# A change to a kernel

A Trainium2 kernel in Tile for eight cores. Each change is traced through the code before it is run; then its result is given, and at the end why.

## The inputs

From the reference program:

~~~python
D_MODEL = 2048
BATCH = 1
SEQ = 256
DEPTH = 2
N_A = DEPTH // 2
N_B = DEPTH - N_A
A_HEADS = 16
Q_LORA = 512
KV_LORA = 512
NOPE_DIM = 128
ROPE_DIM = 64
V_DIM = 128
ROPE_THETA = 10000.0
B_HEADS = 16
B_HEAD_DIM = 128
D_FF = 4 * D_MODEL
Q_BLOCK = 128
NORM_EPS = 1e-6
kernel_name = "yoco_mla_stickbreaking_trunk"
_drawn_inputs = setup_float32
def setup_float32(seed: int = 0) -> dict:
    key = jax.random.key(0)
    ks = jax.random.split(key, 24)
    f32 = jnp.float32
    def w(k, shape, fan_in):
        return jax.random.normal(k, shape, f32) * (fan_in ** -0.5)
    def gain(k, shape):
        return 1.0 + 0.05 * jax.random.normal(k, shape, f32)
    return {
        "x": jax.random.normal(ks[0], (BATCH, SEQ, D_MODEL), f32),
        "a_pre_g": gain(ks[1], (N_A, D_MODEL)),
        "a_post_g": gain(ks[2], (N_A, D_MODEL)),
        "a_w_dq_dkv": w(ks[3], (N_A, D_MODEL, Q_LORA + KV_LORA + ROPE_DIM), D_MODEL),
        "a_q_norm_g": gain(ks[4], (N_A, Q_LORA)),
        "a_kv_norm_g": gain(ks[5], (N_A, KV_LORA)),
        "a_w_uq": w(ks[6], (N_A, Q_LORA, A_HEADS * (NOPE_DIM + ROPE_DIM)), Q_LORA),
        "a_w_ukv": w(ks[7], (N_A, KV_LORA, A_HEADS * (NOPE_DIM + V_DIM)), KV_LORA),
        "a_w_o": w(ks[8], (N_A, A_HEADS * V_DIM, D_MODEL), A_HEADS * V_DIM),
        "kv_norm_g": gain(ks[9], (D_MODEL,)),
        "w_kv_shared": w(ks[10], (D_MODEL, 2 * B_HEADS * B_HEAD_DIM), D_MODEL),
        "b_pre_g": gain(ks[11], (N_B, D_MODEL)),
        "b_post_g": gain(ks[12], (N_B, D_MODEL)),
        "b_w_q": w(ks[13], (N_B, D_MODEL, B_HEADS * B_HEAD_DIM), D_MODEL),
        "b_w_o": w(ks[14], (N_B, B_HEADS * B_HEAD_DIM, D_MODEL), B_HEADS * B_HEAD_DIM),
        "mlp_pre_g": gain(ks[15], (DEPTH, D_MODEL)),
        "mlp_post_g": gain(ks[16], (DEPTH, D_MODEL)),
        "mlp_w_up": w(ks[17], (DEPTH, D_MODEL, D_FF), D_MODEL),
        "mlp_w_down": w(ks[18], (DEPTH, D_FF, D_MODEL), D_FF),
    }
def setup_float32(seed=0):
    import zlib
    import numpy as np
    out = dict(_drawn_inputs(seed))
    spreads = {}
    factors = {'b_pre_g': 6.251}
    for name, (base, spread) in spreads.items():
        noise = np.random.default_rng([zlib.crc32(name.encode()), seed]).standard_normal(out[name].shape)
        drawn = base * np.exp(spread * noise) if base else spread * noise
        out[name] = __import__('jax').numpy.asarray(drawn.astype(out[name].dtype))
    for name, factor in factors.items():
        out[name] = (out[name] * factor).astype(out[name].dtype)
    return out
def setup_inputs():
    return {k: jnp.asarray(v).astype(jnp.bfloat16) for k, v in setup_float32(0).items()}
~~~

## The kernel

This version passes the check below.

~~~python
import numpy as np
import ml_dtypes
import concourse.bass as bass
import concourse.tile as tile
from concourse import mybir
BF = mybir.dt.bfloat16
F32 = mybir.dt.float32
ACT = mybir.ActivationFunctionType
ALU = mybir.AluOpType
AX = mybir.AxisListType
ALL8 = ("core_a", "core_b", "hbm")
EPS = 1e-6
D = 2048
NC_ = 16
NEG = -1.0e30
def input_shard_spec():
    return {
        "a_pre_g": (None, ALL8),
        "a_w_dq_dkv": (None, ALL8, None),
        "a_w_uq": (None, None, ALL8),
        "a_w_ukv": (None, None, ALL8),
        "a_w_o": (None, ALL8, None),
        "b_w_q": (None, None, ALL8),
        "b_w_o": (None, ALL8, None),
        "mlp_w_up": (None, None, ALL8),
        "mlp_w_down": (None, ALL8, None),
    }
def _tables():
    p = np.arange(128)
    ident = np.eye(128, dtype=np.float32)
    ones = np.ones((128, 128), np.float32)
    causal_kq = np.where(p[:, None] > p[None, :], NEG, 0.0)
    causal_qk = np.where(p[None, :] > p[:, None], NEG, 0.0)
    strict_kq = np.where(p[:, None] >= p[None, :], NEG, 0.0)
    sel = (p[:, None] % 16 == np.arange(16)[None, :]).astype(np.float32)
    own = (p[:, None] // 8 == np.arange(16)[None, :]).astype(np.float32)
    tb = np.concatenate([ident, ones, causal_kq, causal_qk, strict_kq, sel, own], axis=1).astype(ml_dtypes.bfloat16)
    pos = np.arange(256, dtype=np.float32)
    inv = (10000.0 ** (-np.arange(0, 64, 2, dtype=np.float32) / 64)).astype(np.float32)
    ang = (pos[:, None] * inv[None, :]).astype(np.float32)
    c, s = np.cos(ang).T, np.sin(ang).T
    cos = np.concatenate([c, c, c, c], axis=0)
    sin = np.concatenate([-s, s, -s, s], axis=0)
    suffix = np.where(p[:, None] > p[None, :], -1.0, 0.0)
    tf = np.concatenate([cos, sin, suffix], axis=1).astype(np.float32)
    rope = np.stack([cos[0:64], sin[0:64]], axis=0).reshape(2, 64, 2, 8, 16)
    rope = rope.transpose(3, 1, 2, 0, 4).reshape(512, 64).astype(np.float32)
    return tb, tf, rope
class _Pinned:
    def __init__(self, tc, eng):
        self.tc, self.eng, self.last, self.on = tc, eng, None, False
    def __getattr__(self, name):
        f = getattr(self.eng, name)
        def call(*a, **k):
            i = f(*a, **k)
            if self.on and self.last is not None:
                self.tc.add_manual_dep(i.ins, self.last.ins.name,
                                       mybir.DependencyInfo(mybir.DependencyClass.NoSync, mybir.DependencyReason.DATA),
                                       reason="issue order")
            if hasattr(i, "ins"):
                self.last = i
            return i
        return call
def kernel(tc, ins, outs):
    nc = tc.nc
    ins = {k: v[:] for k, v in ins.items()}
    out = outs[0][0]
    V, A, T, P, SY = _Pinned(tc, nc.vector), _Pinned(tc, nc.scalar), nc.tensor, nc.gpsimd, nc.sync
    def pinned(fn, *a):
        V.on = A.on = True
        r = fn(*a)
        V.on = A.on = False
        return r
    tb_np, tf_np, to_np = _tables()
    to_d = nc.inline_tensor(to_np, name="tbl_o")
    tb_d = nc.inline_tensor(tb_np, name="tbl_b")
    tf_d = nc.inline_tensor(tf_np, name="tbl_f")
    pid = SY.partition_id()
    import contextlib
    es = contextlib.ExitStack()
    with es:
        cst = es.enter_context(tc.sbuf_pool(name="cst", bufs=1))
        wk = es.enter_context(tc.sbuf_pool(name="wk", bufs=2))
        wp = es.enter_context(tc.sbuf_pool(name="wp", bufs=8))
        ea_es = contextlib.ExitStack()
        ea = ea_es.enter_context(tc.sbuf_pool(name="ea", bufs=1))
        pb = es.enter_context(tc.psum_pool(name="pb", bufs=6))
        py = es.enter_context(tc.psum_pool(name="py", bufs=1))
        def ps(dt=F32, cols=512):
            return pb.tile([128, cols], dt, tag="big", name="psb")
        def w_(shape, dt, tag, bufs=None):
            return wk.tile(shape, dt, tag=tag, name=tag, **({"bufs": bufs} if bufs else {}))
        A.preload_act_table_set("natural_log_exp_and_others")
        recent = []
        win = [3]
        def ld(dst, src):
            i = SY.dma_start(out=dst, in_=src)
            window = win[0]
            if len(recent) >= window:
                tc.add_manual_dep(i.ins, recent[-window].ins.name,
                                  mybir.DependencyInfo(mybir.DependencyClass.Sync, mybir.DependencyReason.DATA),
                                  reason="load window")
            recent.append(i)
        def ldw(dst, src, n):
            m = dst.shape[1] // n
            for i in range(n):
                ld(dst[:, m * i:m * i + m], src[:, m * i:m * i + m])
        rows = lambda ap: ap.rearrange("(c p) -> c p", p=128)
        kpf = lambda ap: ap.rearrange("(c p) f -> p c f", p=128)
        x2 = ins["x"][0]
        dq = ins["a_w_dq_dkv"][0]
        tb = cst.tile([128, tb_np.shape[1]], BF, name="tb")
        ident, ones, m_kq, m_qk, m_st, sel, own = (
            tb[:, 0:128], tb[:, 128:256], tb[:, 256:384], tb[:, 384:512], tb[:, 512:640], tb[:, 640:656], tb[:, 656:672])
        g0r = ea.tile([10, 128], BF, name="g0r")
        g1r = ea.tile([128, 128], BF, name="g1r")
        A.dma_start(out=tb[:], in_=tb_d[:, :])
        A.dma_start(out=g0r[0:2, :], in_=rows(ins["a_pre_g"].flatten()))
        tf = cst.tile([128, 640], F32, name="tf")
        cosT, sinT, sufF = tf[:, 0:256], tf[:, 256:512], tf[:, 512:640]
        cf = cst.tile([128, 3, 128], F32, name="cf")
        nonesF, onesF, identF = cf[:, 0, :], cf[:, 1, :], cf[:, 2, :]
        jk = ea.tile([128, 128], BF, name="jk")
        P.memset(jk[:], 0.25)
        P.memset(nonesF, -1.0)
        P.memset(onesF, 1.0)
        xs = [ea.tile([128, 256], BF, name=f"x{h}") for h in range(2)]
        wd = ea.tile([128, 2, 1088], BF, name="wd")
        xo = ea.tile([32, D], BF, name="xo")
        for h in range(2):
            ld(xs[h][:], x2[128 * h:128 * h + 128, bass.ds(pid * 256, 256)])
        for j in range(2):
            ld(wd[:, j, :], dq[128 * j:128 * j + 128, :])
        for h in range(2):
            ld(xo[16 * h:16 * h + 16, :], x2[bass.ds(pid * 16 + 128 * h, 16), :])
        ropeO = ea.tile([64, 2, 2, 16], F32, name="ropeO")
        ld(ropeO[:].rearrange("p h e t -> p (h e t)"), to_d[bass.ds(pid * 64, 64), :])
        wuq = ea.tile([128, 4, 384], BF, name="wuq")
        ld(wuq[:], kpf(ins["a_w_uq"][0]))
        wukv = ea.tile([128, 4, 2, 256], BF, name="wukv")
        ldw(wukv[:].rearrange("p c h f -> p c (h f)"), kpf(ins["a_w_ukv"][0]), 2)
        ld(tf[:, 0:512], tf_d[:, 0:512])
        A.dma_start(out=g0r[2:6, :], in_=rows(ins["a_q_norm_g"].flatten()))
        A.dma_start(out=g0r[6:10, :], in_=rows(ins["a_kv_norm_g"].flatten()))
        P.dma_start(out=g1r[0:16, :], in_=rows(ins["a_post_g"].flatten()))
        P.dma_start(out=g1r[16:48, :], in_=rows(ins["mlp_pre_g"].flatten()))
        P.dma_start(out=g1r[48:80, :], in_=rows(ins["mlp_post_g"].flatten()))
        P.dma_start(out=g1r[80:96, :], in_=rows(ins["kv_norm_g"].flatten()))
        P.dma_start(out=g1r[96:112, :], in_=rows(ins["b_pre_g"].flatten()))
        P.dma_start(out=g1r[112:128, :], in_=rows(ins["b_post_g"].flatten()))
        wo = [None, None]
        def load_wo(i, pool):
            wo[i] = pool.tile([128, 2, D], BF, name=f"wo{i}")
            src = (ins["a_w_o"] if i == 0 else ins["b_w_o"])[0]
            for j in range(2):
                for k in range(2):
                    ld(wo[i][:, k, 1024 * j:1024 * j + 1024], src[128 * k:128 * k + 128, 1024 * j:1024 * j + 1024])
        load_wo(0, ea)
        ld(sufF, tf_d[:, 512:640])
        up, dn = [[], []], [[], []]
        def load_mlp(l, extra=(), mid=None):
            extra = list(extra)
            for i in range(4):
                t = extra.pop(0) if extra else wp.tile([128, 4096], BF, tag="mw", name=f"up{l}{i}")
                tv = t[:].rearrange("p (c f) -> p c f", c=16)
                ldw(tv, kpf(ins["mlp_w_up"][l][:, 256 * i:256 * i + 256]), 4)
                up[l].append(tv)
            if mid:
                mid()
            for i in range(4):
                t = extra.pop(0) if extra else wp.tile([128, 4096], BF, tag="mw", name=f"dn{l}{i}")
                dn[l].append(t[:].rearrange("p (k f) -> p k f", k=2))
            for j in range(2):
                for i in range(4):
                    src = ins["mlp_w_down"][l][256 * i:256 * i + 256, :].rearrange("(k p) f -> p k f", p=128)
                    for k in range(2):
                        ld(dn[l][i][:, k, 1024 * j:1024 * j + 1024], src[:, k, 1024 * j:1024 * j + 1024])
        load_mlp(0, mid=lambda: win.__setitem__(0, 4))
        lat = [cst.tile([128, 8, 144], BF, name=f"lat{h}") for h in range(2)]
        rsb = [[cst.tile([128, 1024], BF, name=f"rs{h}{j}") for j in range(2)] for h in range(2)]
        agb = [cst.tile([128, 8, 256], BF, name=f"ag{h}") for h in range(2)]
        sgb = [cst.tile([128, 8, 16], F32, name=f"sg{h}") for h in range(2)]
        fin = agb
        hres = [cst.tile([128, 16, 16], F32, name=f"h{h}") for h in range(2)]
        hgn = [cst.tile([128, 16, 16], F32, name=f"hg{h}") for h in range(2)]
        epsc = cst.tile([128, 1], F32, name="epsc")
        V.memset(epsc[:], EPS)
        kr = cst.tile([128, 2, 256], BF, name="kr")
        V.memset(kr[:], 0.0)
        g = cst.tile([128, 152], F32, name="g")
        gg = cst.tile([128, 4, 16], F32, name="gg")
        xT = [ea.tile([128, 2, 128], BF, name=f"xT{h}") for h in range(2)]
        evx = ea.tile([128, 2, 16], F32, name="evx")
        rx = ea.tile([128, 2, 16], F32, name="rx")
        wqr = ea.tile([128, 4, 2, 64], BF, name="wqr")
        wqx = ea.tile([128, 4, 2, 64], BF, name="wqx")
        qT = cst.tile([128, 2, 256], BF, name="qT")
        qr = cst.tile([128, 256], BF, name="qr")
        kT = cst.tile([128, 2, 256], BF, name="kT")
        vt = [cst.tile([128, 2, 128], BF, name=f"v{h}") for h in range(2)]
        oT = [cst.tile([128, 2, 128], BF, name=f"oT{h}") for h in range(2)]
        ev2 = [cst.tile([128, 16], F32, name=f"ev2{h}") for h in range(2)]
        hid = [cst.tile([128, 8, 128], BF, name=f"hid{h}") for h in range(2)]
        shared = [t[:] for t in lat + rsb[0] + rsb[1] + agb + sgb]
        cc = es.enter_context(tc.collective(replica_groups=[list(range(8))], shared_outs=shared, sems=38))
        slot = iter(cc.sems)
        def send(dst, src, **pat):
            s = next(slot)
            inc = cc.remote_dma_broadcast_einops(dst, src, remote_sem=s, **pat)
            cc.wait_inc(s, inc, acquire=[dst])
        es.enter_context(tc.manual_schedule(engines={mybir.EngineType.PE, mybir.EngineType.SP}))
        gv = lambda i: g[:, 16 * i:16 * i + 16]
        g_apost, g_mpre, g_mpost, g_kvn, g_bpre, g_bpost = (
            gv(0), [gv(1), gv(2)], [gv(3), gv(4)], gv(5), gv(6), gv(7))
        g_apre, g_lat = g[:, 128:130], g[:, 130:138]
        def bct(ap, n=16):
            return ap.unsqueeze(2).to_broadcast([128, ap.shape[1], n])
        def b1(ap, n=2):
            return ap.unsqueeze(1).to_broadcast([128, n, ap.shape[1]])
        def rstd(dst, src, scale, shape, bias=None):
            ln = w_(shape, F32, "ln")
            A.activation(ln[:], src, ACT.Ln, scale=scale, bias=bias[:] if bias is not None else 0.0)
            A.activation(dst, ln[:], ACT.Exp, scale=-0.5)
        ab = lambda ap, a=2: ap.rearrange("p (a b) -> p a b", a=a)
        fl = lambda ap: ap.rearrange("p a b -> p (a b)")
        def e_(shape, dt, tag):
            return ea.tile(shape, dt, tag=tag, name=tag)
        def spin(n):
            pj = ps()
            for _ in range(n):
                T.matmul(pj[:, 0:128], lhsT=jk[:], rhs=jk[:], start=True, stop=True)
        def gains0():
            pg = ps(BF, 32)
            T.transpose(pg[:, 0:10], g0r[:], ident[0:10, 0:10])
            V.tensor_copy(g[:, 128:138], pg[:, 0:10])
        def gains1():
            pg = ps(BF, 128)
            T.transpose(pg[:], g1r[:], ident)
            V.tensor_copy(g[:, 0:128], pg[:])
            V.tensor_tensor(gg[:, 0, :], g_apost, g_mpre[0], ALU.mult)
            V.tensor_tensor(gg[:, 1, :], g_bpost, g_mpre[1], ALU.mult)
        def x_tr(h):
            p_ = ps(BF, 256)
            for j in range(2):
                T.transpose(p_[:, 128 * j:128 * j + 128], xs[h][:, 128 * j:128 * j + 128], ident)
            V.tensor_tensor(xT[h][:], ab(p_[:]), bct(g_apre, 128), ALU.mult)
        def latent(h):
            ls = e_([128, 1088], BF, f"ls{h}")
            pp = [ps() for _ in range(3)]
            for i, (c0, c1) in enumerate(((0, 512), (512, 1024), (1024, 1088))):
                for j in range(2):
                    T.matmul(pp[i][:, 0:c1 - c0], lhsT=xT[h][:, j, :], rhs=wd[:, j, c0:c1], start=j == 0, stop=j == 1)
                if i == 1:
                    V.tensor_copy(ls[:, c0:c1], pp[i][:, 0:c1 - c0])
                else:
                    A.activation(ls[:, c0:c1], pp[i][:, 0:c1 - c0], ACT.Copy)
            a2a = dict(rearrange="R (S t) f -> S (R t) f", sizes={"t": 16})
            send(rsb[h][0][:], ls[:, 0:1024], **a2a)
            send(rsb[h][1][:, 0:64], ls[:, 1024:1088], **a2a)
        def x_stat():
            pst = py.tile([128, 32], F32, tag="st", name="pst")
            for h in range(2):
                sq = w_([128, 16, 16], BF, "sq")
                A.activation(sq[:], hres[h][:], ACT.Square)
                for c in range(16):
                    T.matmul(pst[:, 16 * h:16 * h + 16], lhsT=ones, rhs=sq[:, c, :], start=c == 0, stop=c == 15)
            vx = e_([128, 2, 16], F32, "vx")
            V.tensor_scalar(fl(vx[:]), pst[:], 1.0 / D, EPS, ALU.mult, ALU.add)
            V.tensor_scalar(fl(evx[:]), fl(vx[:]), EPS, None, ALU.mult)
            rstd(fl(rx[:]), fl(vx[:]), 1.0, [128, 32])
        def lat_post(h):
            pyl = py.tile([128, 16, 16], F32, tag="y", name="pyt")
            for c in range(8):
                T.matmul(pyl[:, c, :], lhsT=rsb[h][0][:, 128 * c:128 * c + 128], rhs=sel, start=True, stop=True)
            sq = e_([128, 8, 16], BF, f"sql{h}")
            A.activation(sq[:], pyl[:, 0:8, :], ACT.Square)
            t1 = e_([128, 8, 16], F32, f"t1l{h}")
            V.tensor_tensor(t1[:], pyl[:, 0:8, :], bct(g_lat), ALU.mult)
            T.matmul(pyl[0:64, 8, :], lhsT=rsb[h][1][:, 0:64], rhs=sel, start=True, stop=True)
            lb = e_([128, 9, 16], BF, f"lb{h}")
            kw = e_([64, 2, 16], F32, f"kw{h}")
            V.tensor_tensor(kw[:, 0, :], pyl[0:64, 8, :], rx[0:64, h, :], ALU.mult)
            V.tensor_copy(kw[0:32, 1, :], kw[32:64, 0, :])
            V.tensor_copy(kw[32:64, 1, :], kw[0:32, 0, :])
            V.tensor_tensor(kw[:], kw[:], ropeO[:, h], ALU.mult)
            V.tensor_tensor(lb[0:64, 8, :], kw[:, 0, :], kw[:, 1, :], ALU.add)
            V.tensor_copy(lb[64:128, 8, :], lb[0:64, 8, :])
            yield
            pst = py.tile([128, 32], F32, tag="st", name="pst")
            for j in range(2):
                for c in range(4):
                    T.matmul(pst[:, 16 * j:16 * j + 16], lhsT=ones, rhs=sq[:, 4 * j + c, :], start=c == 0, stop=c == 3)
            ms = e_([128, 2, 16], F32, f"msl{h}")
            V.scalar_tensor_tensor(ms[:], ab(pst[:]), 1.0 / 512, b1(evx[:, h, :]), ALU.mult, ALU.add)
            sc = e_([128, 2, 16], F32, f"scl{h}")
            rstd(fl(sc[:]), fl(ms[:]), 1.0, [128, 32])
            V.tensor_tensor(lb[:, 0:8, :].rearrange("p (j c) t -> p j c t", j=2), t1[:].rearrange("p (j c) t -> p j c t", j=2),
                            sc[:].unsqueeze(2).to_broadcast([128, 2, 4, 16]), ALU.mult)
            send(lat[h][:], fl(lb[:]), repeat="R p f -> S p R f")
        def prep_uq():
            w4 = wuq[:].rearrange("p c (h f) -> p c h f", h=2)
            V.tensor_copy(wqr[:], w4[:, :, :, 128:192])
            V.tensor_copy(wqx[:, :, :, 0:32], w4[:, :, :, 160:192])
            V.tensor_copy(wqx[:, :, :, 32:64], w4[:, :, :, 128:160])
        def prep_xo():
            po = ps(BF, 512)
            for c in range(16):
                T.transpose(po[:, 32 * c:32 * c + 32], xo[:, 128 * c:128 * c + 128], ident[0:32, 0:32])
            pv = po[:].rearrange("p (c h t) -> p c h t", c=16, h=2)
            for h in range(2):
                V.tensor_copy(hres[h][:], pv[:, :, h, :])
        def prep_hg():
            for h in range(2):
                P.tensor_tensor(hgn[h][:], hres[h][:], bct(g_mpre[0]), ALU.mult)
        def qkv_a(h):
            tk = slice(128 * h, 128 * h + 128)
            lv4 = lat[h][:].rearrange("p r (c t) -> p r c t", c=9)
            lr = lambda c: lv4[:, :, c, :]
            pq = ps()
            for j in range(2):
                for c in range(4):
                    T.matmul(r8(pq[:, 128 * j:128 * j + 128]), lhsT=wuq[:, c, 192 * j:192 * j + 128], rhs=lr(c), start=c == 0, stop=c == 3)
            A.activation(qT[:, :, tk], ab(pq[:, 0:256]), ACT.Copy)
            pr = ps()
            for j, w in enumerate((wqr, wqx)):
                for c in range(4):
                    T.matmul(r8(pr[:, 128 * j:128 * j + 128]), lhsT=fl(w[:, c, :, :]), rhs=lr(c), start=c == 0, stop=c == 3)
            for j in range(2):
                q = slice(64 * j, 64 * j + 64)
                P.tensor_copy(r8(kr[q, j, tk]), lv4[q, :, 8, :])
            cs = e_([128, 2, 128], F32, f"csq{h}")
            V.tensor_tensor(cs[:, 0, :], cosT[:, tk], pr[:, 0:128], ALU.mult)
            V.tensor_tensor(cs[:, 1, :], sinT[:, tk], pr[:, 128:256], ALU.mult)
            V.tensor_tensor(qr[:, tk], cs[:, 0, :], cs[:, 1, :], ALU.add)
            yield
            pk = ps()
            for j in range(2):
                for c in range(4):
                    T.matmul(r8(pk[:, 128 * j:128 * j + 128]), lhsT=wukv[:, c, j, 0:128], rhs=lr(4 + c), start=c == 0, stop=c == 3)
            lv = e_([128, 4, 128], BF, f"lv{h}")
            P.tensor_copy(lv[:].rearrange("p c (r t) -> p r c t", r=8), lv4[:, :, 4:8, :])
            V.tensor_copy(kT[:, :, tk], ab(pk[:, 0:256]))
            yield
            pv = ps()
            for c in range(4):
                T.matmul(pv[:, 0:256], lhsT=lv[:, c, :], rhs=wukv[:, c, :, 128:256], start=c == 0, stop=c == 3)
            A.activation(fl(vt[h][:]), pv[:, 0:256], ACT.Copy)
        def attn_a(h):
            tk = slice(128 * h, 128 * h + 128)
            nk = h + 1
            pS, pT = ps(), ps()
            for j in range(2):
                o = pS[:, 256 * j:256 * j + 128 * nk]
                T.matmul(o, lhsT=qT[:, j, tk], rhs=kT[:, j, 0:128 * nk], start=True, stop=False)
                T.matmul(o, lhsT=qr[:, tk], rhs=kr[:, j, 0:128 * nk], start=False, stop=False)
                T.matmul(pS[:, 256 * j + 128 * h:256 * j + 128 * h + 128], lhsT=ident, rhs=m_qk, start=False, stop=True)
            nm = w_([128, 2], F32, "nm")
            V.tensor_reduce(nm[:], ab(pS[:])[:, :, 0:128 * nk], AX.X, ALU.max, negate=True)
            dm = w_([128, 2, 128], BF, "dm")
            for j in range(2):
                V.tensor_scalar(dm[:, j, :], ident, nm[:, j:j + 1], None, ALU.mult)
            yield
            for kb in range(nk):
                ks = slice(128 * kb, 128 * kb + 128)
                for j in range(2):
                    o = pT[:, 256 * kb + 128 * j:256 * kb + 128 * j + 128]
                    T.matmul(o, lhsT=kT[:, j, ks], rhs=qT[:, j, tk], start=True, stop=False)
                    T.matmul(o, lhsT=kr[:, j, ks], rhs=qr[:, tk], start=False, stop=False)
                    if kb == h:
                        T.matmul(o, lhsT=ident, rhs=m_kq, start=False, stop=False)
                    T.matmul(o, lhsT=ones, rhs=dm[:, j, :], start=False, stop=True)
            pt = w_([128, 512], BF, "pt")
            A.activation(pt[:, 0:256 * nk], pT[:, 0:256 * nk], ACT.Exp, scale=192.0 ** -0.5)
            yield
            po = ps()
            for kb in range(nk):
                T.matmul(po[:, 256:512], lhsT=ones, rhs=pt[:, 256 * kb:256 * kb + 256], start=kb == 0, stop=kb == nk - 1)
            for j in range(2):
                for kb in range(nk):
                    T.matmul(po[:, 128 * j:128 * j + 128], lhsT=vt[kb][:, j, :],
                             rhs=pt[:, 256 * kb + 128 * j:256 * kb + 128 * j + 128], start=kb == 0, stop=kb == nk - 1)
            rs = w_([128, 256], F32, "rsum", 1)
            ln = w_([128, 256], F32, "lsum", 1)
            A.activation(ln[:], po[:, 256:512], ACT.Ln)
            A.activation(rs[:], ln[:], ACT.Exp, scale=-1.0)
            V.tensor_tensor(fl(oT[h][:]), po[:, 0:256], rs[:], ALU.mult)
        def evac_send(h, prods):
            for j in range(2):
                sb = w_([128, 1024], BF, "send", 4)
                pp = [ps(), ps()]
                yield from prods[j](pp)
                A.activation(sb[:, 0:512], pp[0][:], ACT.Copy)
                V.tensor_copy(sb[:, 512:1024], pp[1][:])
                send(rsb[h][j][:], sb[:], rearrange="R (S t) f -> S (R t) f", sizes={"t": 16})
                yield
        def evac_send4(h, prods):
            for j in range(2):
                sb = w_([128, 1024], BF, "send", 4)
                pp = [ps(), ps()]
                gen = prods[j](pp, True)
                for gi in range(2):
                    o = 512 * gi
                    for _ in range(2):
                        next(gen, None)
                    A.activation(sb[:, o:o + 512], pp[gi][:], ACT.Copy)
                    send(rsb[h][j][:, o:o + 512], sb[:, o:o + 512], rearrange="R (S t) f -> S (R t) f", sizes={"t": 16})
                    yield
        def wo_(i, h):
            def mk(pi):
                def mm(pp):
                    for gi in range(2):
                        c0 = 1024 * pi + 512 * gi
                        for j in range(2):
                            T.matmul(pp[gi][:], lhsT=oT[h][:, j, :], rhs=wo[i][:, j, c0:c0 + 512], start=j == 0, stop=j == 1)
                    return iter(())
                return mm
            return evac_send(h, [mk(pi) for pi in range(2)])
        def stat_mm(sq):
            pst = py.tile([128, 32], F32, tag="st", name="pst")[:, 0:16]
            for c in range(16):
                T.matmul(pst, lhsT=ones, rhs=sq[:, c, :], start=c == 0, stop=c == 15)
            return pst
        def post(h, gcrit, gpost, gnext2, mlp, mode):
            pyt = py.tile([128, 16, 16], F32, tag="y", name="pyt")
            sq = w_([128, 16, 16], BF, "sq")
            t1 = w_([128, 16, 16], F32, "t1")
            pst = py.tile([128, 32], F32, tag="st", name="pst")[:, 0:16]
            def part_sum(j):
                for c in range(8 * j, 8 * j + 8):
                    T.matmul(pst, lhsT=ones, rhs=sq[:, c, :], start=c == 0, stop=c == 15)
            for j in range(2):
                cs = slice(8 * j, 8 * j + 8)
                for c in range(8 * j, 8 * j + 8):
                    T.matmul(pyt[:, c, :], lhsT=rsb[h][j][:, 128 * (c % 8):128 * (c % 8) + 128], rhs=sel, start=True, stop=True)
                if j == 1:
                    part_sum(0)
                A.activation(sq[:, cs, :], pyt[:, cs, :], ACT.Square)
                V.tensor_tensor(t1[:, cs, :], pyt[:, cs, :], bct(gcrit[:, cs]), ALU.mult)
                yield
            part_sum(1)
            r = w_([128, 16], F32, "r")
            if mlp:
                ms = w_([128, 16], F32, "msp")
                V.scalar_tensor_tensor(ms[:], pst, 1.0 / D, ev2[h][:], ALU.mult, ALU.add)
                rstd(r[:], ms[:], 1.0, [128, 16])
            else:
                rstd(r[:], pst, 1.0 / D, [128, 16], epsc)
            rb = b1(r[:], 16)
            V.tensor_tensor(t1[:], t1[:], rb, ALU.mult)
            hb = w_([128, 256], BF, "hb")
            hb3 = hb[:].rearrange("p (c t) -> p c t", c=16)
            V.tensor_tensor(hb3, t1[:], hgn[h][:] if mode == "mlp" else hres[h][:], ALU.add)
            send(agb[h][:], hb[:], repeat="R p f -> S p R f")
            if mode == "mlp":
                t2 = w_([128, 16, 16], F32, "t2")
                V.on = True
                V.tensor_tensor(t2[:], pyt[:], bct(gpost), ALU.mult)
                V.tensor_tensor(t2[:], t2[:], rb, ALU.mult)
                V.tensor_tensor(hres[h][:], t2[:], hres[h][:], ALU.add)
                V.on = False
            else:
                V.tensor_tensor(hres[h][:], t1[:], hres[h][:], ALU.add)
            sq2 = w_([128, 16, 16], BF, "sq")
            A.activation(sq2[:], hres[h][:], ACT.Square)
            yield
            pst2 = stat_mm(sq2)
            if mode == "mlp":
                v = w_([128, 16], F32, "v")
                V.tensor_scalar(v[:], pst2, 1.0 / D, EPS, ALU.mult, ALU.add)
                V.scalar_tensor_tensor(ev2[h][:], v[:], EPS, v[:], ALU.mult, ALU.mult)
            else:
                sr = w_([128, 16], F32, "sr")
                rstd(sr[:], pst2, 1.0 / D, [128, 16], epsc)
                send(sgb[h][:], sr[:], repeat="R p f -> S p R f")
                V.tensor_tensor(hgn[h][:], hres[h][:], bct(gnext2), ALU.mult)
        hTs, evc = [None, None], [None, None]
        def fin_prep(h):
            hp = hgn[h][:].rearrange("p a b -> p (a b)")
            V.tensor_copy(hp.rearrange("p (e t c) -> p c e t", e=2, c=8), hres[h][:].rearrange("p (c e) t -> p c e t", e=2))
            yield
            pf = ps(F32, 256)
            for e in range(2):
                T.matmul(pf[:, 128 * e:128 * e + 128], lhsT=hp[:, 128 * e:128 * e + 128], rhs=identF, start=True, stop=True)
            hTs[h] = w_([128, 256], F32, "hT")
            V.tensor_copy(hTs[h][:], pf[:])
            evc[h] = w_([128, 1], F32, "evc")
            tmp = w_([128, 16], F32, "v")
            V.scalar_tensor_tensor(tmp[:], ev2[h][:], 1.0, own, ALU.mult, ALU.mult, accum_out=evc[h][:])
        def fin_(h, g_, splits):
            pyt = py.tile([128, 16, 16], F32, tag="y", name="pyt")
            pst = py.tile([128, 32], F32, tag="st", name="pst")[:, 0:16]
            sq = w_([128, 16, 16], BF, "sq")
            t1 = w_([128, 256], F32, "t1")
            t1v = t1[:].rearrange("p (e t c) -> p c e t", e=2, c=8)
            c0 = 0
            for c1 in splits:
                for c in range(c0, c1):
                    T.matmul(pyt[:, c, :], lhsT=rsb[h][c // 8][:, 128 * (c % 8):128 * (c % 8) + 128], rhs=sel, start=True, stop=True)
                A.activation(sq[:, c0:c1, :], pyt[:, c0:c1, :], ACT.Square)
                V.tensor_tensor(t1v[:, c0 // 2:c1 // 2], pyt[:, c0:c1, :].rearrange("p (c e) t -> p c e t", e=2),
                                bct(g_[:, c0:c1]).rearrange("p (c e) t -> p c e t", e=2), ALU.mult)
                yield
                for c in range(c0, c1):
                    T.matmul(pst, lhsT=ones, rhs=sq[:, c, :], start=c == 0, stop=c == 15)
                c0 = c1
            pf = ps(F32, 256)
            for e in range(2):
                T.matmul(pf[:, 128 * e:128 * e + 128], lhsT=t1[:, 128 * e:128 * e + 128], rhs=identF, start=True, stop=True)
            tmp = w_([128, 16], F32, "v")
            vc = w_([128, 1], F32, "vc")
            V.scalar_tensor_tensor(tmp[:], pst, 1.0 / D, own, ALU.mult, ALU.mult, accum_out=vc[:])
            lc, rc = w_([128, 1], F32, "lc"), w_([128, 1], F32, "rc")
            A.activation(lc[:], vc[:], ACT.Ln, bias=evc[h][:])
            A.activation(rc[:], lc[:], ACT.Exp, scale=-0.5)
            fs = w_([128, 256], BF, "fs")
            V.scalar_tensor_tensor(fs[:], pf[:], rc[:], hTs[h][:], ALU.mult, ALU.add)
            dst = out[128 * h:128 * h + 128, :].rearrange("(r t) (c f) -> (t c) r f", t=16, f=256)
            n = 64 if h == 0 else 32
            for k in range(128 // n):
                q = slice(n * k, n * k + n)
                send(fin[h][q], fs[q, :], repeat="R p f -> S p R f")
                (SY if k % 2 == 0 else A).dma_start(out=dst[q], in_=fin[h][q])
        def hsrc(h, c):
            return agb[h][:].rearrange("p r (c t) -> p r c t", c=16)[:, :, c, :]
        def r8(ap):
            return ap.rearrange("p (r t) -> p r t", r=8)
        def up_(l, h):
            for q in range(2):
                p_ = ps()
                for j in range(4):
                    n = 4 * q + j
                    for c in range(16):
                        T.matmul(r8(p_[:, 128 * j:128 * j + 128]),
                                 lhsT=up[l][n // 2][:, c, 128 * (n % 2):128 * (n % 2) + 128], rhs=hsrc(h, c),
                                 start=c == 0, stop=c == 15)
                        if c == 7:
                            yield
                    if j == 3:
                        rl = w_([128, 512], F32, "rl")
                        A.activation(rl[:], p_[:], ACT.Relu)
                        V.tensor_tensor(fl(hid[h][:, 4 * q:4 * q + 4, :]), rl[:], p_[:], ALU.mult)
                    yield
        def down_(l, h, last=False):
            def mk(pi):
                def mm(pp, by_group=False):
                    order = [(0, 0), (1, 0), (0, 1), (1, 1)] if pi == 0 and not by_group else [(0, 0), (0, 1), (1, 0), (1, 1)]
                    for n, (gi, kh) in enumerate(order):
                        c0 = 1024 * pi + 512 * gi
                        for k in range(4 * kh, 4 * kh + 4):
                            T.matmul(pp[gi][:], lhsT=hid[h][:, k, :], rhs=dn[l][k // 2][:, k % 2, c0:c0 + 512],
                                     start=k == 0, stop=k == 7)
                        if n < 3 or by_group:
                            yield
                return mm
            return (evac_send4 if last else evac_send)(h, [mk(pi) for pi in range(2)])
        def prep_b():
            for c in range(16):
                V.on = A.on = True
                V.tensor_scalar(wq[:, c, :], wq[:, c, :], g_bpre[:, c:c + 1], 128.0 ** -0.5, ALU.mult, ALU.mult)
                V.tensor_scalar(wkv[:, c, :, :], wkv[:, c, :, :], g_kvn[:, c:c + 1], None, ALU.mult)
                V.on = A.on = False
                yield
        def qkv_b(h):
            tk = slice(128 * h, 128 * h + 128)
            sb = b1(sgb[h][:].rearrange("p r t -> p (r t)"))
            p1 = ps()
            specs = [(0, wq, None, 0), (1, wq, None, 1), (2, wkv, 0, 0), (3, wkv, 0, 1), (0, wkv, 1, 0), (1, wkv, 1, 1)]
            for n, (i, w, sec, hd) in enumerate(specs):
                if n == 4:
                    p2 = ps()
                p_ = p1 if n < 4 else p2
                for c in range(16):
                    l = w[:, c, 128 * hd:128 * hd + 128] if sec is None else w[:, c, sec, 128 * hd:128 * hd + 128]
                    T.matmul(r8(p_[:, 128 * i:128 * i + 128]), lhsT=l, rhs=hsrc(h, c), start=c == 0, stop=c == 15)
                    if c == 7:
                        yield
                if n == 3:
                    V.tensor_tensor(qT[:, :, tk], ab(p1[:, 0:256]), sb, ALU.mult)
                    V.tensor_tensor(kT[:, :, tk], ab(p1[:, 256:512]), sb, ALU.mult)
                yield
            vT = w_([128, 2, 128], BF, "vT")
            V.tensor_tensor(vT[:], ab(p2[:, 0:256]), sb, ALU.mult)
            yield
            p3 = ps(BF, 256)
            for j in range(2):
                T.transpose(p3[:, 128 * j:128 * j + 128], vT[:, j, :], ident)
            A.activation(fl(vt[h][:]), p3[:], ACT.Copy)
        def attn_b(h):
            tk = slice(128 * h, 128 * h + 128)
            nk = h + 1
            W = 256 * nk
            pz = ps()
            for kb in range(nk):
                for j in range(2):
                    o = pz[:, 256 * kb + 128 * j:256 * kb + 128 * j + 128]
                    T.matmul(o, lhsT=kT[:, j, 128 * kb:128 * kb + 128], rhs=qT[:, j, tk], start=True, stop=kb != h)
                    if kb == h:
                        T.matmul(o, lhsT=ident, rhs=m_st, start=False, stop=True)
            z = pz[:, 0:W]
            az = w_([128, 512], F32, "az", 1)
            A.activation(az[:, 0:W], z, ACT.Abs)
            A.activation(az[:, 0:W], az[:, 0:W], ACT.Exp, scale=-1.0)
            A.activation(az[:, 0:W], az[:, 0:W], ACT.Ln, bias=1.0)
            sp = w_([128, 512], F32, "sp", 1)
            V.scalar_tensor_tensor(sp[:, 0:W], z, 0.0, az[:, 0:W], ALU.max, ALU.add)
            zl = w_([128, 512], F32, "zl", 1)
            V.scalar_tensor_tensor(zl[:, 0:W], z, 0.0, az[:, 0:W], ALU.min, ALU.subtract)
            yield
            pu = ps()
            for kb in range(nk):
                o = pu[:, 256 * kb:256 * kb + 256]
                T.matmul(o, lhsT=sufF, rhs=sp[:, 256 * kb:256 * kb + 256], start=True, stop=kb == nk - 1)
                if kb < nk - 1:
                    T.matmul(o, lhsT=nonesF, rhs=sp[:, 256:512], start=False, stop=True)
            V.tensor_tensor(zl[:, 0:W], zl[:, 0:W], pu[:, 0:W], ALU.add)
            pt = w_([128, 512], BF, "pt")
            A.activation(pt[:, 0:W], zl[:, 0:W], ACT.Exp)
            yield
            po = ps()
            for j in range(2):
                for kb in range(nk):
                    T.matmul(po[:, 128 * j:128 * j + 128], lhsT=vt[kb][:, j, :],
                             rhs=pt[:, 256 * kb + 128 * j:256 * kb + 128 * j + 128], start=kb == 0, stop=kb == nk - 1)
            V.tensor_copy(fl(oT[h][:]), po[:, 0:256])
        def run(*gs):
            for q in gs:
                for _ in q:
                    pass
        def step(q, n=1):
            for _ in range(n):
                next(q, None)
        def weave(main, at):
            k = 0
            for _ in main:
                for q in at.get(k, ()):
                    next(q, None)
                k += 1
        def every(bg, n, m, at=None):
            t = {k: list(v) for k, v in (at or {}).items()}
            for k in range(0, m, n):
                t.setdefault(k, []).append(bg)
            return t
        V.tensor_copy(identF, ident)
        spin(28)
        gains0()
        x_tr(0)
        x_tr(1)
        latent(0)
        latent(1)
        prep_xo()
        x_stat()
        prep_uq()
        gains1()
        prep_hg()
        spin(16)
        lp = [lat_post(h) for h in range(2)]
        step(lp[0])
        run(lp[0])
        step(lp[1])
        run(lp[1])
        spin(24)
        qa = [qkv_a(h) for h in range(2)]
        aa = [attn_a(h) for h in range(2)]
        step(qa[0], 2)
        step(aa[0])
        run(qa[0])
        step(qa[1])
        step(aa[0])
        step(qa[1])
        run(aa[0])
        run(qa[1])
        run(wo_(0, 0))
        mkpost = lambda l, h: post(h, gg[:, l, :], g_apost if l == 0 else g_bpost, None, False, "mlp")
        p0, p1 = mkpost(0, 0), mkpost(0, 1)
        step(aa[1])
        step(aa[1])
        step(p0)
        run(aa[1])
        step(p0)
        step(p0)
        run(wo_(0, 1))
        run(p0)
        step(p1)
        spin(20)
        step(p1)
        u = up_(0, 0)
        step(u, 2)
        step(p1)
        ea_es.close()
        la = es.enter_context(tc.sbuf_pool(name="la", bufs=1, reuse_waits="tile"))
        wq = la.tile([128, 16, 256], BF, name="wq")
        wkv = la.tile([128, 16, 2, 256], BF, name="wkv")
        bq = kpf(ins["b_w_q"][0])
        bkv = [kpf(ins["w_kv_shared"][:, bass.ds(pid * 256 + 2048 * j, 256)]) for j in range(2)]
        for m in range(4):
            cs = slice(4 * m, 4 * m + 4)
            ld(wq[:, cs], bq[:, cs])
            for j in range(2):
                ld(wkv[:, cs, j, :], bkv[j][:, cs])
        load_wo(1, la)
        weave(u, {8: [p1]})
        load_mlp(1, [la.tile([128, 4096], BF, name=f"mwx{i}") for i in range(3)])
        pbg = prep_b()
        run(up_(0, 1), p1)
        weave(down_(0, 0), {k: [pbg] for k in range(8)})
        q0 = post(0, g_mpost[0], g_mpost[0], g_mpre[1], True, "b")
        weave(down_(0, 1), {0: [pbg], 1: [pbg, pbg], 2: [q0], 3: [q0, pbg], 4: [q0, pbg], 5: [pbg], 6: [q0, pbg], 7: [pbg]})
        run(pbg)
        q1 = post(1, g_mpost[0], g_mpost[0], g_mpre[1], True, "b")
        k0, k1 = qkv_b(0), qkv_b(1)
        ab0, ab1 = attn_b(0), attn_b(1)
        step(k0, 3)
        step(q1)
        step(k0, 2)
        step(q1)
        step(k0, 1)
        step(q1)
        step(k0, 4)
        step(ab0)
        step(k0, 2)
        step(ab0)
        run(k0)
        step(q1)
        step(k1, 2)
        run(ab0, q1)
        run(wo_(1, 0))
        p0 = mkpost(1, 0)
        step(k1, 5)
        step(p0)
        step(k1, 1)
        step(p0)
        step(k1, 1)
        step(p0)
        step(ab1)
        run(k1)
        u = up_(1, 0)
        step(u, 2)
        step(ab1)
        step(u, 2)
        step(p0)
        run(ab1)
        step(u, 2)
        run(wo_(1, 1))
        p1 = mkpost(1, 1)
        weave(u, {4: [p1], 5: [p1], 7: [p1]})
        weave(down_(1, 0), {3: [p1], 4: [p1]})
        f0 = fin_(0, g_mpost[1], (8, 16))
        fp = [fin_prep(h) for h in range(2)]
        weave(up_(1, 1), {0: [fp[0]], 1: [fp[0]], 3: [f0], 5: [f0], 7: [f0], 9: [fp[1]], 11: [fp[1]]})
        run(*fp, f0)
        run(down_(1, 1, True))
        run(fin_(1, g_mpost[1], (8, 12, 16)))
~~~

## The check

Each version is built for the chip and then run in the instruction-level simulator with its race detector on. The run must end, and the outputs must be finite and agree with the reference within bounds. A version can fail by a data race, a semaphore race, a deadlock, NaN or inf, wrong values, a read of memory that it has not written, or a refusal by the build. The simulator fills memory that was never written with NaN and refuses most reads of bytes that still belong to an earlier tile. Tile gives a tile its slot at its first write; tiles of one tag take their slots in the order in which the code first writes them, while other ready work may be reordered; a deadlock over slots is found when the kernel is built. The race detector takes semaphore waits and drains, with what follows from them, as order. Queue order serves between TensorE's matmuls and transposes, except in the row-tile case below; on another engine it does not order a compute instruction's write after an earlier compute instruction's read, whatever the distance. It also counts as data races, when nothing orders them, two engines on one PSUM bank and 32-partition quadrant, reads included; two matmuls from different row tiles of one tiling mode into one bank and quadrant; and two Pool instructions in which different Q7 cores both read or both write the same 16 partitions, the cores being counted from each operand's start partition. A wait on an engine's compute instruction covers its earlier compute instructions. Most reads of SBUF or PSUM bytes last written under another tensor's name are refused, padding included.

## Change 1, to the kernel above

~~~diff
--- before.py
+++ after.py
@@ -93,13 +93,16 @@
         A.preload_act_table_set("natural_log_exp_and_others")
         recent = []
         win = [3]
+        sync = mybir.DependencyInfo(mybir.DependencyClass.Sync, mybir.DependencyReason.DATA)
+        gate = [None]
         def ld(dst, src):
             i = SY.dma_start(out=dst, in_=src)
+            if gate[0] is not None:
+                tc.add_manual_dep(i.ins, gate[0].ins.name, sync, reason="load gate")
+                gate[0] = None
             window = win[0]
             if len(recent) >= window:
-                tc.add_manual_dep(i.ins, recent[-window].ins.name,
-                                  mybir.DependencyInfo(mybir.DependencyClass.Sync, mybir.DependencyReason.DATA),
-                                  reason="load window")
+                tc.add_manual_dep(i.ins, recent[-window].ins.name, sync, reason="load window")
             recent.append(i)
         def ldw(dst, src, n):
             m = dst.shape[1] // n
@@ -129,17 +132,20 @@
         xo = ea.tile([32, D], BF, name="xo")
         for h in range(2):
             ld(xs[h][:], x2[128 * h:128 * h + 128, bass.ds(pid * 256, 256)])
+        for h in range(2):
+            ld(xo[16 * h:16 * h + 16, :], x2[bass.ds(pid * 16 + 128 * h, 16), :])
         for j in range(2):
             ld(wd[:, j, :], dq[128 * j:128 * j + 128, :])
-        for h in range(2):
-            ld(xo[16 * h:16 * h + 16, :], x2[bass.ds(pid * 16 + 128 * h, 16), :])
         ropeO = ea.tile([64, 2, 2, 16], F32, name="ropeO")
+        wuq = ea.tile([128, 4, 384], BF, name="wuq")
+        wukv = ea.tile([128, 4, 2, 256], BF, name="wukv")
+        ldw(wuq[:], kpf(ins["a_w_uq"][0]), 2)
         ld(ropeO[:].rearrange("p h e t -> p (h e t)"), to_d[bass.ds(pid * 64, 64), :])
-        wuq = ea.tile([128, 4, 384], BF, name="wuq")
-        ld(wuq[:], kpf(ins["a_w_uq"][0]))
-        wukv = ea.tile([128, 4, 2, 256], BF, name="wukv")
-        ldw(wukv[:].rearrange("p c h f -> p c (h f)"), kpf(ins["a_w_ukv"][0]), 2)
-        ld(tf[:, 0:512], tf_d[:, 0:512])
+        def load_att():
+            ldw(wukv[:].rearrange("p c h f -> p c (h f)"), kpf(ins["a_w_ukv"][0]), 2)
+            ld(tf[:, 0:512], tf_d[:, 0:512])
+            load_wo(0, ea)
+            load_up(0, (0, 1))
         A.dma_start(out=g0r[2:6, :], in_=rows(ins["a_q_norm_g"].flatten()))
         A.dma_start(out=g0r[6:10, :], in_=rows(ins["a_kv_norm_g"].flatten()))
         P.dma_start(out=g1r[0:16, :], in_=rows(ins["a_post_g"].flatten()))
@@ -155,27 +161,23 @@
             for j in range(2):
                 for k in range(2):
                     ld(wo[i][:, k, 1024 * j:1024 * j + 1024], src[128 * k:128 * k + 128, 1024 * j:1024 * j + 1024])
-        load_wo(0, ea)
-        ld(sufF, tf_d[:, 512:640])
         up, dn = [[], []], [[], []]
-        def load_mlp(l, extra=(), mid=None):
+        def load_up(l, which, extra=()):
             extra = list(extra)
-            for i in range(4):
+            for i in which:
                 t = extra.pop(0) if extra else wp.tile([128, 4096], BF, tag="mw", name=f"up{l}{i}")
                 tv = t[:].rearrange("p (c f) -> p c f", c=16)
                 ldw(tv, kpf(ins["mlp_w_up"][l][:, 256 * i:256 * i + 256]), 4)
                 up[l].append(tv)
-            if mid:
-                mid()
+        def load_dn(l):
             for i in range(4):
-                t = extra.pop(0) if extra else wp.tile([128, 4096], BF, tag="mw", name=f"dn{l}{i}")
+                t = wp.tile([128, 4096], BF, tag="mw", name=f"dn{l}{i}")
                 dn[l].append(t[:].rearrange("p (k f) -> p k f", k=2))
             for j in range(2):
                 for i in range(4):
                     src = ins["mlp_w_down"][l][256 * i:256 * i + 256, :].rearrange("(k p) f -> p k f", p=128)
                     for k in range(2):
                         ld(dn[l][i][:, k, 1024 * j:1024 * j + 1024], src[:, k, 1024 * j:1024 * j + 1024])
-        load_mlp(0, mid=lambda: win.__setitem__(0, 4))
         lat = [cst.tile([128, 8, 144], BF, name=f"lat{h}") for h in range(2)]
         rsb = [[cst.tile([128, 1024], BF, name=f"rs{h}{j}") for j in range(2)] for h in range(2)]
         agb = [cst.tile([128, 8, 256], BF, name=f"ag{h}") for h in range(2)]
@@ -294,7 +296,7 @@
             V.scalar_tensor_tensor(ms[:], ab(pst[:]), 1.0 / 512, b1(evx[:, h, :]), ALU.mult, ALU.add)
             sc = e_([128, 2, 16], F32, f"scl{h}")
             rstd(fl(sc[:]), fl(ms[:]), 1.0, [128, 32])
-            V.tensor_tensor(lb[:, 0:8, :].rearrange("p (j c) t -> p j c t", j=2), t1[:].rearrange("p (j c) t -> p j c t", j=2),
+            hbi[h] = V.tensor_tensor(lb[:, 0:8, :].rearrange("p (j c) t -> p j c t", j=2), t1[:].rearrange("p (j c) t -> p j c t", j=2),
                             sc[:].unsqueeze(2).to_broadcast([128, 2, 4, 16]), ALU.mult)
             send(lat[h][:], fl(lb[:]), repeat="R p f -> S p R f")
         def prep_uq():
@@ -420,6 +422,7 @@
             for c in range(16):
                 T.matmul(pst, lhsT=ones, rhs=sq[:, c, :], start=c == 0, stop=c == 15)
             return pst
+        hbi = [None, None]
         def post(h, gcrit, gpost, gnext2, mlp, mode):
             pyt = py.tile([128, 16, 16], F32, tag="y", name="pyt")
             sq = w_([128, 16, 16], BF, "sq")
@@ -450,6 +453,7 @@
             hb = w_([128, 256], BF, "hb")
             hb3 = hb[:].rearrange("p (c t) -> p c t", c=16)
             V.tensor_tensor(hb3, t1[:], hgn[h][:] if mode == "mlp" else hres[h][:], ALU.add)
+            hbi[h] = V.last
             send(agb[h][:], hb[:], repeat="R p f -> S p R f")
             if mode == "mlp":
                 t2 = w_([128, 16, 16], F32, "t2")
@@ -645,18 +649,22 @@
         gains0()
         x_tr(0)
         x_tr(1)
+        prep_xo()
         latent(0)
         latent(1)
-        prep_xo()
+        gate[0] = V.last
+        load_att()
         x_stat()
         prep_uq()
         gains1()
         prep_hg()
-        spin(16)
+        spin(6)
         lp = [lat_post(h) for h in range(2)]
         step(lp[0])
+        spin(4)
         run(lp[0])
         step(lp[1])
+        spin(4)
         run(lp[1])
         spin(24)
         qa = [qkv_a(h) for h in range(2)]
@@ -669,21 +677,31 @@
         step(qa[1])
         run(aa[0])
         run(qa[1])
+        spin(6)
         run(wo_(0, 0))
+        gate[0] = V.last
+        ld(sufF, tf_d[:, 512:640])
+        load_up(0, (2, 3))
         mkpost = lambda l, h: post(h, gg[:, l, :], g_apost if l == 0 else g_bpost, None, False, "mlp")
         p0, p1 = mkpost(0, 0), mkpost(0, 1)
         step(aa[1])
+        spin(14)
         step(aa[1])
         step(p0)
+        spin(6)
         run(aa[1])
         step(p0)
         step(p0)
+        gate[0] = hbi[0]
+        win[0] = 4
+        load_dn(0)
         run(wo_(0, 1))
         run(p0)
-        step(p1)
-        spin(20)
+        spin(12)
         step(p1)
         u = up_(0, 0)
+        step(u, 2)
+        step(p1)
         step(u, 2)
         step(p1)
         ea_es.close()
@@ -699,7 +717,8 @@
                 ld(wkv[:, cs, j, :], bkv[j][:, cs])
         load_wo(1, la)
         weave(u, {8: [p1]})
-        load_mlp(1, [la.tile([128, 4096], BF, name=f"mwx{i}") for i in range(3)])
+        load_up(1, range(4), [la.tile([128, 4096], BF, name=f"mwx{i}") for i in range(3)])
+        load_dn(1)
         pbg = prep_b()
         run(up_(0, 1), p1)
         weave(down_(0, 0), {k: [pbg] for k in range(8)})
~~~

### Trace

1. Hunks in order.
- `ld`: adds `gate`, a one-shot Sync dependency from a load to an earlier instruction, and one reused object `sync`.
- Early loads: `xo` goes ahead of `wd`; `wuq` becomes two pieces; `wukv`, `tf[:, 0:512]`, `wo[0]` and `up0`, `up1` move into `load_att`.
- `load_mlp` is split into `load_up` and `load_dn` (pool `wp`, tag `mw`, 8 slots).
- `lat_post` and `post` record `hbi[h]`.
- Main sequence: `prep_xo` before `latent`; gates at three places; spins resized and added (PSUM tag `big`, 6 slots); `p1` woven later with `u`.
- Layer 1: `load_up(1, range(4), ...)` then `load_dn(1)`.

2. Names. `load_att` calls `load_wo` and `load_up`, which are defined below it. Are they bound when called? It is first called after `latent(1)`, long after both `def` lines. `hbi = [None, None]` is executed before any `lat_post` generator is stepped, because the generators are made in the main sequence. `_Pinned.call` returns `i`, so `hbi[h] = V.tensor_tensor(...)` holds an instruction. This closes.

3. First gate. `gate[0] = V.last` follows `latent(1)`, whose last V instruction is `V.tensor_copy(ls[:, c0:c1], ...)` for i == 1. It needs `xT[1]`, `wd` and `g_apre`, all loaded before the gate or on A's queue. The gated load is the first `wukv` half; `gate[0] = None` then clears it. SP keeps code order under `manual_schedule`, so everything behind waits too.
Does anything before the gate need a load behind it? `prep_xo` needs `xo` and `tb`; `x_tr` needs `xs`; `latent` needs `wd`. None is behind. Between the gate and `qkv_a`, `lat_post` needs `ropeO` and `prep_uq` needs `wuq`, both loaded early. No cycle.

4. Second gate. After `run(wo_(0, 0))`, `V.last` is the copy `sb[:, 512:1024]` of j = 1. It needs `wo[0]`, loaded in `load_att`, and `oT[0]`, which needs `wukv`, `cosT` and `sinT`, also there. The gated load is `sufF`, read first in `attn_b`. Then `load_up(0, (2, 3))`, read by `up_(0, 0)` from n = 4. All these follow, so there is no cycle here.

5. Third gate, `gate[0] = hbi[0]`. Which instruction is it? `p0` is stepped once, then `run(aa[1])`, then twice. `post` yields after j = 0, after j = 1, and after the `sq2` activation, so the third step has executed `hbi[h] = V.last` just after the `hb3` write. It is the `hb` addition and replaces the `lat_post` value. It needs the partial sums of `rsb[0]` from the peers, sent in `wo_(0, 0)` by every core, and `hgn[0]`. None needs `sufF`, `up2`, `up3` or a `dn` load. `load_dn(0)` is read first in `down_(0, 0)`. Closed, across cores too.

6. Could the sends sit on SP behind a blocked load? The issuing engine of `remote_dma_broadcast_einops` is not printed. Each send that a gate depends on is nevertheless written before the gated load. The long block is layer 1: `up13` needs a slot that the four `up0` and four `dn0` tiles hold until `up_(0, 1)` has read the first. If the sends were issued on SP, their order against it would matter. In the old order `p1` took three steps before `ea_es.close()`, including `send(agb[1])`. In the new order, `step(p1)`, `step(u, 2)`, `step(p1)`, `step(u, 2)`, `step(p1)` is again three. So `agb[1]` is still sent ahead of the block.

7. `u`'s yield count. `up_` yields twice per n for 8 values of n, 16 in all. Old: 2 steps taken, 14 left; new: 4 taken, 12 left, so `weave(u, {8: [p1]})` still reaches k = 8. There `p1` runs its fourth segment, the `ev2[1]` statistics, and `run(up_(0, 1), p1)` finds it finished. The first four steps use `up[0][0]` only. The `up[0]` list is built as 0, 1 then 2, 3, so the index `n // 2` is right.

8. `mw` slots. Layer 0 first writes are up00, up01, up02, up03, then dn00..dn03 at j = 0: eight tiles for eight slots, with no wait. Layer 1 puts three `up` tiles in `la`, then up13 and four `dn` tiles in `wp`: the same five as before, in the same order. `extra` is never passed to `load_dn`, and the old list of three was used up by the `up` loop.

9. PSUM `big`. Each `spin` takes one tile, written by PE only. Can it meet six held tiles? At `spin(14)`, `aa[1]` holds `pS`, read by the `tensor_reduce` already traced; `pT` is not yet written. At the following `spin(6)`, `pT` has its `ACT.Exp` reader traced. At the `lat_post` spins only `py` tiles are live. At `spin(6)` before `wo_(0, 0)` and at `spin(12)`, earlier tiles have their readers in the code already. `prep_xo` has one tile ahead of `latent`'s six, and its readers precede `latent`. No PE wait is on a later PE instruction. Between different live `big` tiles, the Trainium skill's bank rule against two engines on one bank is met by each having its own bank.

10. `py` tags `y` and `st`, one slot each. `p0` is run out (`run(p0)`) before `p1`'s first step; `u` uses neither. `lat_post` keeps lp[0] whole before lp[1], with spins only between. Closed.

11. Operands and coverage. `ldw(wuq[:], ..., 2)` has `dst.shape[1]` = 4, so m = 2: pieces 0:2 and 2:4 cover all four chunks, with matching source. `wuq` is still read whole by `prep_uq` and `qkv_a`. `xo` rows 0:16 and 16:32 are both loaded. `sufF` plus 0:512 cover `tf`'s 640 columns.

12. Pool `ea`. Every `spin` reads `jk` from `ea`; is one traced after `ea_es.close()`? The last is `spin(12)`, before it. `wo[0]` and `wukv` are now written later but still in `ea` and read before the close. Same tiles, so the space is unchanged; the `la` loads wait per tile on release.

13. Remote buffers. Do the peers' writes still follow local reads? `rsb[0]` is rewritten by `wo_(0, 0)` only after `lat[0]` has come from all cores, each after reading `rsb[0]`. `agb`, `sgb` and `rsb` sends keep their number and order, since `prep_xo` and spins send nothing. The 38 semaphores are taken in the same code order.

14. Window. `win[0] = 4` now starts at `load_dn(0)`; before that it is 3. `recent[-window]` always names an earlier load on the same queue. Only the amount in flight changes. Pool instructions keep their code order; `prep_hg` finds `hres` ready earlier.

15. Weighing. No fault was found. The riskiest access is the gated `load_dn(0)` on `hbi[0]`, closed because the third `step(p0)` has set it and its inputs need nothing queued behind. The residue is the builder's handling of a Sync dependency from a V instruction to a load. Forecast: the change alters timing only and passes.

Verdict before the run: it passes the check (chance of passing: 88 in 100).

### Result

The version passed the check.

## Why change 1 passed

A near version deadlocked:

~~~text
concourse.bass_interp.DeadlockException: Deadlock detected!
Tile pst_859 (needed by I-860, InstMatmult from kernel.py::423) is waiting for a slot of tag 'st' of pool 'py' (bufs=1); all of that tag's slots are held by pst_813.
Tile up13_1079 (needed by I-1080, InstDMACopy from kernel.py::99) is waiting for a slot of tag 'mw' of pool 'wp' (bufs=8); all of that tag's slots are held by dn00_755, dn01_756, dn02_757, dn03_758, up00_294, up01_299, up02_627, up03_632.
If the tiles on a line above must be live at the same time, raise bufs= for their tag or give some of them another tag.
[cut]
~~~

From that version to this one:

~~~diff
--- before.py
+++ after.py
@@ -697,4 +697,5 @@
         load_dn(0)
         run(wo_(0, 1))
+        run(p0)
         spin(12)
         step(p1)
@@ -702,5 +703,4 @@
         step(u, 2)
         step(p1)
-        step(p0)
         step(u, 2)
         step(p1)
~~~

The place that could break most easily is tag `st` of pool `py`, which has one slot. `post` uses two `st` tiles in turn. The first is written by `part_sum(0)` in the second step and finished by `part_sum(1)` in the third; the second is taken by `stat_mm(sq2)` in the fourth. PE is under `manual_schedule`, so it follows code order.

In this version `run(p0)` stands before the first `step(p1)`. So `p0`'s last tile is written and read before `p1`'s `part_sum(0)` takes the slot, and no other tile of `st` is written between `p1`'s remaining steps.

The near version lacks `run(p0)` and has `step(p0)` between `p1`'s second and third steps. The message places I-860 at line 423, the matmul of `stat_mm`, so `pst_859` is `p0`'s `stat_mm` tile, the only one written there before `p1`'s sum is finished. `pst_813` is numbered after `dn00_755`, and `p0` made its own sum tile before `load_dn(0)`, so `pst_813` is `p1`'s sum, half accumulated. PE waits there for a slot that only `part_sum(1)`, later on PE, lets finish. The rule, one slot per tag held until its tile's accesses are done, comes from the code's `bufs=1` and the message.

The `up13_1079` line is likely downstream: `up00_294` is freed only by `up_(0, 1)`, still later on PE.

On a chip. No chip run of this version is shown, and a pass in the simulator leaves that open.

The trace in hindsight. The forecast was right. Step 10 decided it: `p0` is run out before `p1`'s first step, and `u` uses neither `py` tag. Recounted: `p0` is stepped three times before `load_dn(0)`, and `run(p0)` takes the fourth segment. Step 15 ranked the gated `load_dn(0)` as riskiest, while the near run shows the `st` slot to be the closer danger; that is ranking, not a wrong fact. The pass settles step 15's doubt about a Sync dependency from a V instruction to a load, as far as the build and simulator go. Step 6 left open which engine issues the sends and rested on code order instead.

To carry over. When generators that share a one-slot PSUM tag are interleaved on an engine kept in code order, check that no other generator's new tile of that tag is first written between two partial accumulations of the held one.
